# One conditioned block: convolution, linear-recurrence mixing and a gated feed-forward network

A Trainium2 kernel in Tile, and a series of changes to it. Each change is traced through the code, then its result is given.

The kernel processes 1024 tokens in two halves of 512 with channels on the partitions, and the recurrence runs in four quarters of 256. `project` streams its weights through `weight`, which splits each block into a high and a low part, and sums three matmuls per block into a PSUM bank. Convolution taps are generators advanced by `next(filler[0], None)` beside the projections, and some of their instructions are pinned with `tc.keep_in_program_order`. Intermediate blocks such as `mixed`, `ud`, `md`, `x1d` and `ad` pass through DRAM tiles. Order comes from data dependencies, from the slot count of each pool tag and from the scheduling priorities set around blocks of code.

## The inputs

The reference program's inputs, by name, type and shape:

~~~text
x: float32 [1, 1024, 1024]
c: float32 [1, 1024]
ada_w: float32 [1, 1024, 6144]
ada_b: float32 [1, 6144]
mix_pre_g: float32 [1, 1024]
mix_post_g: float32 [1, 1024]
w_in: float32 [1, 1024, 2848]
conv_dw_w: float32 [1, 31, 512]
conv_dw_b: float32 [1, 512]
conv_ln_g: float32 [1, 512]
conv_ln_b: float32 [1, 512]
rwkv_mu: float32 [1, 1824]
w0: float32 [1, 512]
w2: float32 [1, 64, 512]
a0: float32 [1, 512]
a2: float32 [1, 64, 512]
g2: float32 [1, 160, 512]
k_k: float32 [1, 512]
k_a: float32 [1, 512]
r_k: float32 [1, 8, 64]
lnx_g: float32 [1, 512]
lnx_b: float32 [1, 512]
w_out: float32 [1, 1024, 1024]
ffn_pre_g: float32 [1, 1024]
ffn_post_g: float32 [1, 1024]
w_up: float32 [1, 1024, 5632]
ffn_dw_w: float32 [1, 3, 5632]
ffn_dw_b: float32 [1, 5632]
w_down: float32 [1, 2816, 1024]
~~~

## The kernel

This version passes the check below. Parts that the changes do not touch are left out, as marked.

~~~python
import math
import numpy as np
import concourse.bass as bass
import concourse.tile as tile
from concourse import mybir
F32 = mybir.dt.float32
F32R = mybir.dt.float32r
AF = mybir.ActivationFunctionType
ALU = mybir.AluOpType
PSUM = bass.MemoryType.PSUM
DRAM = bass.MemoryType.DRAM
P = 128
D = 1024
T = 1024
HT = 512
NK = D // P
QT = HT // 2
CW = 512
NQ = 7
NFF = 2816
NU = NFF // P
NM = 2 * NU
KC = 31
DEC = math.exp(-0.5)
# ... lines 25 to 33 left out
NPV = _n
# ... lines 35 to 40 left out
NCC = _m
# ... lines 42 to 56 left out
def build(nc, tc, I, O):
    V, S, G, TE = nc.vector, nc.scalar, nc.gpsimd, nc.tensor
    cp = tc.alloc_tile_pool(name="const", bufs=1)
    wp = tc.alloc_tile_pool(name="w", bufs=3)
    dr = tc.alloc_tile_pool(name="dr", bufs=1, space=DRAM)
    hp = tc.alloc_tile_pool(name="hp", bufs=8)
    x0p = tc.alloc_tile_pool(name="x0p", bufs=1)
    def slot(pool, tag, name, n=HT, bufs=1, dt=F32):
        return pool.tile([P, n], dt, name=f"{tag}_{name}", tag=tag, bufs=bufs)
    x0 = [slot(x0p, "x", f"0_{k}", bufs=8) for k in range(NK)]
    pv = cp.tile([P, NPV], F32, name="pv")
    cst = cp.tile([P, NCC], F32, name="cst")
    w2a2 = cp.tile([P, 512], F32, name="w2a2")
    first = lambda: tc.high_priority(offset=1000000)
    with first():
        for k in range(NK):
# ... lines 73 to 75 left out
            if k == 5:
                nc.sync.dma_start(cst, I["cst"])
    def col(name, j=0, n=1):
        o = _cols[name] + j
        return pv[:, o:o + n]
    def cc(name, n):
        return cst[:, _cc[name]:_cc[name] + n]
# ... lines 83 to 86 left out
    EPS_RMS, EPS_LN, EPS_LNX = 1e-6, 1e-5, 64e-5
    small = cp.tile([P, 6], F32, name="small")
# ... lines 89 to 91 left out
    om = cp.tile([P, 15], F32, name="om")
    V.tensor_scalar(om, col("mu", 0, 15), -1.0, 1.0, ALU.mult, ALU.add)
    V.tensor_scalar(oka, col("k_a", 0, 4), -0.5, 1.0, ALU.mult, ALU.add)
    mod = cp.tile([P, 48], F32, name="mod")
    sc = cp.tile([P, 8], F32, name="sc")
# ... lines 97 to 103 left out
    carry_q = cp.tile([P, 15], F32, name="carry_q")
    carry_z = cp.tile([P, NM, 2], F32, name="carry_z")
    ps_pool = tc.alloc_tile_pool(name="ps", bufs=1, space=PSUM)
    def bank(name, tag="s", bufs={"m": 2, "s": 1, "w": 2, "c": 1, "y": 1, "v": 1}):
        return ps_pool.tile([P, 512], F32, name=name, tag=tag, bufs=bufs[tag])
    def weight(src, name, n=512, pool=wp, bufs=3, e=G):
        w = slot(pool, "w", name, n, bufs)
        nc.sync.dma_start(w, src)
        hi = slot(pool, "wh", name, n, bufs, F32R)
        S.copy(hi, w)
        lo = slot(pool, "wl", name, n, bufs, F32R)
        e.tensor_tensor(lo, w, hi.bitcast(F32), ALU.subtract)
        return hi, lo
    spare, rate = iter(()), 1
    def project(ps, src, x, name, n=P, k0=0, k1=None, *args):
        K = len(x)
        for k0 in range(k0, k1 or K, 4):
            kn = min(4, K - k0)
            wh, wl = weight(src[:, k0 * n:(k0 + kn) * n], f"{name}_{k0}", kn * n, *args)
            for _ in range(rate):
                next(spare, None)
            for k in range(k0, k0 + kn):
                o = slice((k - k0) * n, (k - k0 + 1) * n)
                xh, xl = x[k]
                TE.matmul(ps, wh[:, o], xh, start=k == 0, stop=False)
                TE.matmul(ps, wh[:, o], xl, start=False, stop=False)
                TE.matmul(ps, wl[:, o], xh, start=False, stop=k == K - 1)
    def rstd(acc, name, rhs, nh, scale, epsv, guard=None, tag="x", b="m", behind=False):
        cps = bank(f"c_{name}", b)
        accs = acc if isinstance(acc, list) else [acc]
        n = 4 * nh * len(accs)
        for i in range(4 * len(accs)):
            TE.matmul(cps[:, i * nh:(i + 1) * nh], accs[i // 4][:, i % 4 * P:(i % 4 + 1) * P], rhs, start=True, stop=True)
        return rstd_of(cps, name, n, scale, epsv, guard, tag, behind)
    def rstd_of(cps, name, n, scale, epsv, guard=None, tag="x", behind=False):
        r = cp.tile([P, n], F32, name=f"r_{name}", tag=f"rs{tag}", bufs=1 if n > 8 else 2)
        x = cp.tile([P, n], F32, name=f"rx_{name}", tag=f"rx{tag}", bufs=1)
        if guard is None:
            i = V.tensor_scalar(x, cps[:, :n], scale, epsv, ALU.mult, ALU.add)
            if behind:
                tc.keep_in_program_order(i)
        else:
            V.tensor_scalar(x, cps[:, :n], scale, guard * guard, ALU.mult, ALU.max)
        G.tensor_tensor(r, x, MHALF.broadcast_to([P, n]), ALU.pow)
        return r
    class Squares:
        def __init__(self, name, n, b):
            self.name, self.n, self.k, self.ps = name, n, 0, bank(f"c_{name}", b)
        def add(self, sq):
            for i in range(2):
                TE.matmul(self.ps[:, i:i + 1], sq[:, i * P:(i + 1) * P], ones, start=self.k == 0 and i == 0,
                          stop=self.k == self.n - 1 and i == 1, skip_group_check=True)
            self.k += 1
        def rstd(self):
            return rstd_of(self.ps, self.name, 2, 1.0 / D, EPS_RMS)
    def bcast(r, name, nh, rx=None, b="m"):
        rb = bank(f"rb_{name}", b)
        nt = 4 if nh > 1 else r.shape[1]
        if nh > 1:
            rx = rx.rearrange("p (a j) -> p a j", a=4)
            S.copy(rx.rearrange("p a (h j) -> p (a h) j", h=nh), r.unsqueeze(2).broadcast_to([P, 4 * nh, P // nh]))
        for tt in range(nt):
            lt = rx[:, tt] if nh > 1 else r[:, tt:tt + 1].broadcast_to([P, P])
            TE.matmul(rb[:, tt * P:(tt + 1) * P], lt, ident, start=True, stop=True)
        return rb
    def sumsq(tiles, name, pool):
        acc = slot(pool, "xa", name)
        for k, t in enumerate(tiles):
            sq = acc if k == 0 else slot(pool, "sq", f"{name}{k}", bufs=2)
            S.activation(sq, t, AF.Square, bias=ZERO)
            if k:
                V.tensor_tensor(acc, acc, sq, ALU.add)
        return acc
    def h_slot(name, dt=F32R):
        return slot(hp, "hl", name, HT, 9, dt)
    def modulate(x, g, b, name, e=None):
        hh = slot(hp, "hh", name, HT, 8, F32R)
        S.activation(x, x, AF.Identity, scale=g, bias=b)
        S.copy(hh, x)
        hl = h_slot(name)
        (e or G).tensor_tensor(hl, x, hh.bitcast(F32), ALU.subtract)
        return hh, hl
    def load_h(src, name):
        x = h_slot(f"x{name}", F32)
        nc.sync.dma_start(x, src)
        return x
    with first():
        rb = bcast(rstd(sumsq(x0, "x0", x0p), "x0", ones, 1, 1.0 / D, EPS_RMS), "x0", 1)
    gm = mod[:, 8:16]
    def ada_cols(j, src, name, pool, tag, bufs, apool, atag, b="m", share=()):
        acc = slot(apool, atag, name, bufs=2 if share else 1)
        accs = [acc]
        for k in range(NK):
            w = slot(pool, tag, f"ad{name}_{k}", bufs=bufs)
            nc.sync.dma_start(w, src[k])
            if k % 8 in share:
                t = slot(apool, atag + "s", f"{name}_{k}", bufs=4)
                S.activation(t, w, AF.Identity, scale=sc[:, k:k + 1], bias=ZERO)
                if len(accs) == 1:
                    accs.append(t)
                else:
                    G.tensor_tensor(accs[1], accs[1], t, ALU.add)
            elif k == 0:
                V.tensor_scalar(acc, w, sc[:, 0:1], None, ALU.mult)
            else:
                V.scalar_tensor_tensor(acc, w, sc[:, k:k + 1], acc, ALU.mult, ALU.add)
            yield
        ps = bank(f"adr{name}", b)
        if share:
            V.tensor_tensor(acc, acc, accs[1], ALU.add)
        for m in range(4):
            TE.matmul(ps[:, m:m + 1], acc[:, m * P:(m + 1) * P], ones, start=True, stop=True)
        V.tensor_tensor(mod[:, j:j + 4], ps[:, 0:4], col("ada_b", j, 4), ALU.add)
    def ada_rest(groups, slab, ahead, last, b):
        todo = [(g, z, k) for g in groups for z in range(2) for k in range(NK)]
        tiles = {}
        def fetch(i):
            if i < len(todo):
                g, z, k = todo[i]
                tiles[i] = slab(i, f"adb{g}{z}_{k}")
                nc.sync.dma_start(tiles[i], I["ada2"][g, z, k])
        for i in range(ahead):
            fetch(i)
        for i, (g, z, k) in enumerate(todo):
            fetch(i + ahead)
            w, name = tiles.pop(i), f"b{g}{z}"
            if k == 0:
                acc = bank(f"ad{name}", b)
                V.tensor_scalar(acc, w, sc[:, 0:1], None, ALU.mult)
            else:
                o = last(name) if k == NK - 1 else acc
                V.scalar_tensor_tensor(o, w, sc[:, k:k + 1], acc, ALU.mult, ALU.add)
            if k == NK - 1:
                j = 16 + 8 * g + 4 * z
                ps = bank(f"adr{name}")
                for m in range(4):
                    TE.matmul(ps[:, m:m + 1], o[:, m * P:(m + 1) * P], ones, start=True, stop=True)
                V.tensor_tensor(mod[:, j:j + 4], ps[:, 0:4], col("ada_b", j, 4), ALU.add)
            yield
    h = [None] * NK
    started = {}
    def start(z):
        for part in (1, 0):
            j = part * 8 + 4 * z
            for _ in ada_cols(j, I["ada1"][part, z], f"a{part}{z}", x0p, "aw", 16, x0p, "aa", share=(2, 5)):
                pass
            if part == 1:
                V.scalar_tensor_tensor(gm[:, 4 * z:4 * z + 4], mod[:, j:j + 4], 1.0, col("mix_pre_g", 4 * z, 4), ALU.add, ALU.mult)
        for k in range(4 * z, 4 * z + 4):
            i = V.tensor_tensor(x0[k], x0[k], rb, ALU.mult)
            if z:
                tc.keep_in_program_order(i)
        for k in range(4 * z, 4 * z + 4):
            h[k] = modulate(x0[k], gm[:, k:k + 1], mod[:, k:k + 1], f"0_{k}", (V, G)[k % 2])
    with first():
        start(0)
    for i, (m, tag) in enumerate(zip((8, 10, 11, 12, 13, 14), "svwwcy")):
        started[m] = bank(f"p_first{m}", tag)
        project(started[m], I["w_in"][m], h, f"first{m}", P, 0, 4, x0p, 6, (G, V)[i % 2])
    nc.sync.dma_start(w2a2, I["w2a2"])
    with first():
        start(1)
    x0p.release()
    cv = tc.alloc_tile_pool(name="cv", bufs=1, side="right")
    rw = tc.alloc_tile_pool(name="rw", bufs=1, reuse_waits="tile")
    wk = tc.alloc_tile_pool(name="wk", bufs=1, reuse_waits="tile")
    tmp_pool = [rw]
    filler = [iter(())]
    def tmp(name, n=HT, dt=F32):
        return tmp_pool[0].tile([P, HT + 2], dt, name=f"q_{name}", tag="q", bufs=NQ)[:, :n]
    H0, H1 = slice(0, 64), slice(64, 128)
    HS = ((H0, 0), (H1, 1))
    mixed = [[dr.tile([P, HT], F32, name=f"mx{half}_{k}") for k in range(8)] for half in range(2)]
    sd = [dr.tile([2, 4, 8, 64, 64], F32, name=f"sd{i}") for i in range(2)]
    def in_tile(h, m, name, n=P):
        k0 = 4 if m in started else 0
        ps = started.pop(m) if k0 else bank(f"p_{name}", "m")
        project(ps[:n], I["w_in"][m] if n == P else I["w_inl"], h, name, n, k0)
        return ps
# ... lines 283 to 296 left out
    ud = [[dr.tile([P, HT], F32, name=f"u{half}_{ct}") for ct in range(4)] for half in range(2)]
    def glu(h, half, ct):
        pg = in_tile(h, 2 * ct + 1, f"ug{half}_{ct}")
        sg = tmp(f"sg{half}_{ct}")
        S.activation(sg, pg, AF.Tanh, scale=0.5, bias=ZERO)
        pu = in_tile(h, 2 * ct, f"u{half}_{ct}")
        u = tmp(f"u{half}_{ct}")
        V.scalar_tensor_tensor(u, sg, 1.0, pu, ALU.add, ALU.mult)
        nc.sync.dma_start(ud[half][ct], u)
        next(filler[0], None)
    def conv(half, accs, taps):
        cw = lambda ct, k: col("conv_w", ct * KC + k)
        def load(ct):
            u = slot(cv, "cu3" if ct == 3 else "cu", f"{half}_{ct}", 30 + HT)
            if half == 0:
                G.memset(u[:, 0:30], 0.0)
            else:
                nc.sync.dma_start(u[:, 0:30], ud[0][ct][:, HT - 30:])
            nc.sync.dma_start(u[:, 30:], ud[half][ct])
            accs[ct] = slot(cv, f"cacc{ct}", f"{half}_{ct}")
            return u
        def vector():
            for ct in range(3):
                u, acc = load(ct), bank(f"cv{half}_{ct}", "v")
                yield V.tensor_scalar(acc, u[:, 0:HT], cw(ct, 0), col("conv_b", ct), ALU.mult, ALU.add)
                for k in range(1, KC):
                    o = accs[ct] if k == KC - 1 else acc
                    yield V.scalar_tensor_tensor(o, u[:, k:k + HT], cw(ct, k), acc, ALU.mult, ALU.add)
        def scalar():
            u, acc = load(3), accs[3]
            yield S.activation(acc, u[:, 0:HT], AF.Identity, scale=cw(3, 0), bias=col("conv_b", 3))
            for k in range(1, KC):
                t = slot(cv, "ctmp", f"{half}_{k}", bufs=2)
                i = S.activation(t, u[:, k:k + HT], AF.Identity, scale=cw(3, k), bias=ZERO)
                G.tensor_tensor(acc, acc, t, ALU.add)
                yield i
        v, s = vector(), scalar()
        n = 0
        while n < 3 * KC:
            for j in range(taps):
                i = next(v, None)
                if i is not None and j == 0:
                    tc.keep_in_program_order(i)
                if n % 3 == 0:
                    i = next(s, None)
                    if i is not None:
                        tc.keep_in_program_order(i)
                n += 1
            yield
    def conv_norm(accs, half, b):
        s = slot(cv, "cu", f"s{half}", 30 + HT)[:, :HT]
        V.tensor_tensor(s, accs[0], accs[1], ALU.add)
        V.tensor_tensor(s, s, accs[2], ALU.add)
        V.tensor_tensor(s, s, accs[3], ALU.add)
        mean = bank(f"cm{half}", b)
        TE.matmul(mean, nmean, s, start=True, stop=True)
        s2 = slot(cv, "cu3", f"s2{half}", 30 + HT)[:, :HT]
        for ct in range(4):
            V.tensor_tensor(accs[ct], accs[ct], mean, ALU.add)
            sq = s2 if ct == 0 else slot(cv, "ctmp", f"sq{half}_{ct}", bufs=2)
            S.activation(sq, accs[ct], AF.Square, bias=ZERO)
            if ct:
                G.tensor_tensor(s2, s2, sq, ALU.add)
        rb = bcast(rstd(s2, f"cv{half}", ones, 1, 1.0 / CW, EPS_LN, tag="c", b=b), f"cv{half}", 1, b=b)
        for ct in range(4):
            V.tensor_tensor(accs[ct], accs[ct], rb, ALU.mult)
            t = slot(cv, "ctmp", f"th{half}_{ct}", bufs=2)
            S.activation(t, accs[ct], AF.Tanh, scale=col("ln_g", ct), bias=col("ln_b", ct))
            S.activation(accs[ct], accs[ct], AF.Identity, scale=col("ln_g", ct), bias=col("ln_b", ct))
            V.scalar_tensor_tensor(accs[ct], t, 1.0, accs[ct], ALU.add, ALU.mult)
            if half:
                nc.sync.dma_start(mixed[half][ct], accs[ct])
    def lora(h, half):
        la = rw.tile([P, HT], F32, name=f"la{half}", tag="la", bufs=2)
        shifted(in_tile(h, 8, f"la{half}"), half, 12, la)
        S.activation(la[:64], la[:64], AF.Tanh, bias=ZERO[:64])
        return la
    def split_in(x, hh, hl):
        S.copy(hh, x)
        V.tensor_tensor(hl, x, hh.bitcast(F32), ALU.subtract)
        return hh, hl
    def split3(t, x, low):
        S.copy(t, x)
        V.tensor_tensor(t[low], x[low], t[low].bitcast(F32), ALU.subtract)
    gated = [[dr.tile([P, HT], F32, name=f"gt{half}_{p}") for p in range(4)] for half in range(2)]
    def gate_in(h, half):
# ... lines 383 to 394 left out
    def gate_out(parts, half):
# ... lines 396 to 398 left out
        nc.sync.dma_start(g2b, I["g2b"])
        w3 = slot(wp, "wh", f"g23{half}", HT, 3, F32R)[:96]
        split3(w3, g2b, slice(64, 96))
        for p in range(4):
            gb = bank(f"gt{half}{p}", "m")
            o = slice(p * P, (p + 1) * P)
            TE.matmul(gb, wh[:, o], gh, start=True, stop=False)
            TE.matmul(gb, wh[:, o], gl, start=False, stop=False)
            TE.matmul(gb, wl[:, o], gh, start=False, stop=False)
            TE.matmul(gb, w3[:, o], e3, start=False, stop=True)
            t = tmp(f"gt{half}_{p}")
            S.copy(t, gb)
            nc.sync.dma_start(gated[half][p], t)
    v3 = lambda t: t.rearrange("p (c t) -> p c t", c=8)
    flat = lambda t: t.rearrange("p i t -> p (i t)")
    bmask = lambda m, r, k: m[r].unsqueeze(1).broadcast_to([m[r].shape[0], k, 64])
    def shared_slot(tag, name):
        return slot(cv, tag, name).rearrange("p (i t) -> p i t", i=2)
    def v_tiles(half):
        new = lambda q, g: rw.tile([P, 2, QT], F32, name=f"v{2 * half + q}{g}", tag="v", bufs=5)
        t = {(q, g): new(q, g) for q, g in ((0, 0), (0, 1), (1, 0), (1, 1))}
        return [[t[q, g] for q in range(2)] for g in range(2)]
    def in_group(h, half, g, v):
        def new(x, q):
            if half == 0 and g == q == 1:
                return shared_slot({"k": "cacc1", "r": "cacc3"}[x], f"{x}{half}{g}")
            return rw.tile([P, 2, QT], F32, name=f"{x}{2 * half + q}{g}", tag=x, bufs=3)
        kvr = [[new("k", q) for q in range(2)], v, [new("r", q) for q in range(2)]]
        for i in range(2):
            p = 2 * g + i
            for x in range(3):
                shifted(in_tile(h, 10 + 3 * p + x, f"{'kvr'[x]}{half}{p}"), half, (4, 8, 0)[x] + p, [t[:, i] for t in kvr[x]])
        return kvr
    kvd = [[dr.tile([P, 2, 2, QT], F32, name=f"{x}d{g}") for x in "kvr"] for g in range(2)]
    def group_out(h, g):
        for i in range(2):
            p = 2 * g + i
            for x in range(3):
                t = tmp(f"{'kvr'[x]}1{p}")
                shifted(in_tile(h, 10 + 3 * p + x, f"{'kvr'[x]}1{p}"), 1, (4, 8, 0)[x] + p, t)
                nc.sync.dma_start(kvd[g][x][:, :, i], t.rearrange("p (q t) -> p q t", q=2))
    def group_back(q, g):
        kvr = []
        for x in range(3):
            t = rw.tile([P, 2, QT], F32, name=f"{'kvr'[x]}{q}{g}", tag="kvr"[x], bufs=(3, 5, 3)[x])
            nc.sync.dma_start(t, kvd[g][x][:, q % 2])
            kvr.append({q % 2: t})
        return kvr
    class Group:
        pass
    def prep(q, g, kvr, la, pcs, sa):
        s = Group()
        s.q, s.g, s.n = q, g, f"{q}{g}"
        n = s.n
        k, v, r_ = (flat(t[q % 2]) for t in kvr)
        s.v = v
        pairs = [(2 * g + i, slice(i * QT, (i + 1) * QT)) for i in range(2)]
        las = la[:, (q % 2) * QT:(q % 2 + 1) * QT]
        pw, pa = bank(f"w{n}"), bank(f"a{n}")
        cs = slot(rw, "einv", f"cs{n}")
        a_ = slot(rw, "a", n)
        for p, o in pairs:
            for ps, r in ((pw, H0), (pa, H1)):
                TE.matmul(ps[:, o], w2a2[r, p * P:(p + 1) * P], las[r], start=True, stop=True)
        for p, o in pairs:
            S.activation(cs[:, o], pw[:, o], AF.Tanh, scale=0.5, bias=col("w0", p))
# ... lines 465 to 468 left out
        ep = rw.tile([P, 8, 65], F32, name=f"ep{n}", tag="ep", bufs=1)
# ... lines 470 to 486 left out
        two = lambda name, sh: [wk.tile([P, 4] + sh, F32, name=f"{name}{x}{n}", tag=f"{name}{x}", bufs=3 + x) for x in range(2)]
# ... lines 488 to 491 left out
        bk = wk.tile([P, 8, 2, 64], F32, name=f"bk{n}", tag="bk", bufs=2)
# ... lines 493 to 507 left out
        s.bv = dr.tile([P, HT], F32, name=f"bvd{n}", tag="bvd", bufs=4)
        nc.sync.dma_start(s.bv, bv)
        s.at = at = wk.tile([P, 8, 64], F32, name=f"at{n}", tag="at", bufs=4)
# ... lines 511 to 531 left out
    def inverse(q, sa, sdg):
        ab = wk.tile([P, 272], F32, name=f"ab{q}", tag="rsb", bufs=1)
# ... lines 534 to 537 left out
        dp = wk.tile([P, 528], F32, name=f"dm{q}", tag="dm", bufs=1)
# ... lines 539 to 541 left out
        def blocks(t, n):
            v = t.rearrange("p (b x) -> p b x", x=17 * n)[:, :, 0:16 * n]
            return v.rearrange("p b (s t) -> p b s t", t=16)[:, :, :, 0:n]
# ... lines 545 to 574 left out
    def merge(gs, sdg):
        for s in gs:
            s.dd = dd = wk.tile([P, 2, 8, 64], F32, name=f"dd{s.n}", tag="bk", bufs=2)
# ... lines 578 to 595 left out
    def values(q, c, gs):
        uv = wk.tile([P, 4, 2, 64], F32, name=f"uv{q}_{c}", tag="uv", bufs=2)
        vb = bank(f"vb{q}_{c}", "w")[:, 0:256].rearrange("p (j i) -> p j i", j=4)
        for s in gs:
            for i in range(2):
                t = s.v[:, i * QT + c * 64:i * QT + (c + 1) * 64]
                TE.matmul(vb[H1, 2 * s.g + i], t[H0], cblk[H0, 0:64], start=True, stop=True)
                TE.matmul(vb[H0, 2 * s.g + i], t[H1], cblk[H1, 64:128], start=True, stop=True)
        for r, x in ((H1, 0), (H0, 1)):
            S.copy(uv[r, :, x, :], vb[r])
        return uv
    def chain(q, gs, pcs, zv):
        if zv is None:
            zv = wk.tile([P, 4, 2, 64], F32, name="zv0", tag="zv", bufs=2)
            for r, hh in HS:
                V.memset(zv[r, :, hh, :], 0.0)
        ys = rw.tile([P, 4, QT], F32, name=f"ys{q}", tag="ys", bufs=1)
        nx = values(q, 0, gs)
        for c in range(4):
            uv = nx
            for r, x in ((H1, 0), (H0, 1)):
                S.copy(zv[r, :, x, :], uv[r, :, x, :])
            last = q == 3 and c == 3
            if not last:
                zn = wk.tile([P, 4, 2, 64], F32, name=f"zv{q}_{c}", tag="zv", bufs=2)
                for r, hh in HS:
                    G.tensor_tensor(zn[r, :, hh, :], zv[r, :, hh, :], pcs[r, :, c].unsqueeze(2).broadcast_to([64, 4, 64]), ALU.mult)
            x = c // 2
            jobs = [(s, 2 * s.g + i, i * 4 + c, i * 2 + c % 2) for s in gs for i in range(2)]
            cb = bank(f"ch{q}_{c}", "c").rearrange("p (x i t) -> p x i t", x=2, i=4)
            yb = bank(f"y{q}_{c}", "y").rearrange("p (x i t) -> p x i t", x=2, i=4)
            rs = wk.tile([P, 272], F32, name=f"rs{q}_{c}", tag="rsb", bufs=1)[:, 0:256].rearrange("p (i t) -> p i t", i=4)
            for s, j, ci, d in jobs:
                for r, hh in HS:
                    TE.matmul(cb[r, 0, j], s.rkp[x][:, d, 1 + hh, :], zv[:, j, hh, :], start=True, stop=True)
            V.tensor_copy(rs[H0], cb[H0, 0])
            S.copy(rs[H1], cb[H1, 0])
            for s, j, ci, d in jobs:
                for r, hh in HS:
                    TE.matmul(cb[r, 1, j], s.wt[r, ci], rs[r, j], start=True, stop=True)
            if c < 3:
                nx = values(q, c + 1, gs)
            V.tensor_copy(uv[H0, :, 0, :], cb[H0, 1])
            S.copy(uv[H1, :, 1, :], cb[H1, 1])
            if not last:
                for s, j, ci, d in jobs:
                    for r, hh in HS:
                        TE.matmul(yb[r, 0, j], s.bkt[x][:, d, r], uv[:, j, hh, :], start=True, stop=True)
                for r, hh in HS:
                    V.tensor_tensor(zn[r, :, hh, :], yb[r, 0], zn[r, :, hh, :], ALU.add)
            for s, j, ci, d in jobs:
                for r, hh in HS:
                    TE.matmul(yb[r, 1, j], uv[:, j, hh, :], s.mq[x][:, d, hh, :], start=j == 0, stop=False, skip_group_check=True)
            for s, j, ci, d in jobs:
                for r, hh in HS:
                    TE.matmul(yb[r, 1, j], zv[r, j, hh, :], s.rkp[x][r, d, 0, :], start=False, stop=j == 3, skip_group_check=True)
            S.copy(ys[:, :, c * 64:(c + 1) * 64], yb[:, 1])
            if not last:
                zv = zn
        return ys, zv
# ... lines 656 to 677 left out
    x1d = [[dr.tile([P, HT], F32, name=f"x1{half}_{k}") for k in range(8)] for half in range(2)]
    gpm, gf, gpf = mod[:, 16:24], mod[:, 32:40], mod[:, 40:48]
    def gains():
        V.tensor_tensor(gpm, mod[:, 16:24], col("mix_post_g", 0, 8), ALU.mult)
        V.scalar_tensor_tensor(gf, mod[:, 32:40], 1.0, col("ffn_pre_g", 0, 8), ALU.add, ALU.mult)
    def mix_in(half):
        xs = [load_h(mixed[half][k], f"o{half}{k}") for k in range(8)]
        return [split_in(x, slot(hp, "hh", f"o{half}{k}", HT, 8, F32R), h_slot(f"o{half}{k}")) for k, x in enumerate(xs)]
    mtags = ("ctmp", "ctmp", "cu", "cu3", "cacc0", "cacc1", "cacc2", "cacc3")
    def mix_in_q(q, hl):
        o = slice(q * QT, (q + 1) * QT)
        for k in range(4, 8):
            x = tmp(f"mi{q}{k}", QT)
            nc.sync.dma_start(x, mixed[0][k][:, o])
            hh, lo = hl[k]
            split_in(x, hh[:, o], lo[:, o])
    def out_proj_q(q, hl, ms):
        o = slice(q * QT, (q + 1) * QT)
        sums = Squares(f"m0{q}", 8, "v")
        for m in range(8):
            ps = bank(f"o0{q}{m}", "m")[:, :QT]
            project(ps, I["w_out"][m], [(hh[:, o], lo[:, o]) for hh, lo in hl], f"o0{q}{m}", P, 0, None, wp, 3, (G, V)[m % 2])
            t = ms[m][:, o]
            S.copy(t, ps)
            sq = tmp(f"sqm{q}{m}", QT)
            S.activation(sq, t, AF.Square, bias=ZERO)
            sums.add(sq)
        return sums
    def channel_in_q(q, sums, hl, ms):
        o = slice(q * QT, (q + 1) * QT)
        rb = bcast(sums.rstd(), f"m0{q}", 1, b="c")[:, :QT]
        sums = Squares(f"f0{q}", 4, "y")
        xs = []
        for k in range(8):
            while len(xs) < min(k + 3, 8):
                xs.append(tmp(f"xr0{q}_{len(xs)}", QT))
                nc.sync.dma_start(xs[-1], I["xT"][0, len(xs) - 1][:, o])
            t = ms[k][:, o]
            V.scalar_tensor_tensor(t, t, gpm[:, k:k + 1], rb, ALU.mult, ALU.mult)
            (V, G)[k % 2].tensor_tensor(t, t, xs[k], ALU.add)
            nc.sync.dma_start(x1d[0][k][:, o], t)
            sq = tmp(f"sqf{q}{k}", QT)
            S.activation(sq, t, AF.Square, bias=ZERO)
            if k % 2:
                V.tensor_tensor(sq, sq, before, ALU.add)
                sums.add(sq)
            before = sq
        rb = bcast(sums.rstd(), f"f0{q}", 1, b="c")[:, :QT]
        for k, (hh, lo) in enumerate(hl):
            t, g, b = ms[k][:, o], gf[:, k:k + 1], mod[:, 24 + k:25 + k]
            V.scalar_tensor_tensor(t, t, g, rb, ALU.mult, ALU.mult)
            if k % 2:
                S.activation(t, t, AF.Identity, bias=b)
                S.copy(hh[:, o], t)
                G.tensor_tensor(lo[:, o], t, hh[:, o].bitcast(F32), ALU.subtract)
            else:
                S.activation(hh[:, o], t, AF.Identity, bias=b)
                V.scalar_tensor_tensor(lo[:, o], t, b, hh[:, o].bitcast(F32), ALU.add, ALU.subtract)
    def acts_in(j):
        x = slot(fa, "ax", f"{j}", bufs=3)
        nc.sync.dma_start(x, ad[j])
        return split_in(x, slot(fa, "ah", f"0_{j}", HT, NU, F32R), slot(fa, "al", f"0_{j}", HT, NU, F32R))
    md = [[dr.tile([P, HT], F32, name=f"md{half}_{m}") for m in range(8)] for half in range(2)]
    def square_sum(acc, x, k, name):
        if k == 0:
            acc = tmp(f"acc{name}")
            S.activation(acc, x, AF.Square, bias=ZERO)
        else:
            sq = tmp(f"sq{name}{k}")
            S.activation(sq, x, AF.Square, bias=ZERO)
            V.tensor_tensor(acc, acc, sq, ALU.add)
        return acc
    def x_rstd(half):
        acc = cp.tile([P, 8], F32, name=f"xacc{half}")
# ... lines 752 to 756 left out
        x = cp.tile([P, 4], F32, name=f"rx_x{half}")
        r = cp.tile([P, 4], F32, name=f"r_x{half}")
# ... lines 759 to 761 left out
        return r
    def out_proj(half, ins):
        acc = None
        for m in range(8):
            ps = bank(f"o{half}{m}", "m")
            project(ps, I["w_out"][m], ins, f"o{half}{m}")
            t = tmp(f"m{half}_{m}")
            S.copy(t, ps)
            nc.sync.dma_start(md[half][m], t)
            acc = square_sum(acc, t, m, f"o{half}")
        return acc
    def channel_in(half, acc, b):
        rb = bcast(rstd(acc, f"m{half}", ones, 1, 1.0 / D, EPS_RMS, b=b), f"m{half}", 1, b=b)
        ts = [load_h(md[half][k], f"f{half}_{k}") for k in range(8)]
        xs = []
        for k in range(8):
            while len(xs) < min(k + 4, 8):
                xs.append(tmp(f"xr{half}_{len(xs)}"))
                nc.sync.dma_start(xs[-1], I["xT"][half, len(xs) - 1])
            t = ts[k]
            V.scalar_tensor_tensor(t, t, gpm[:, k:k + 1], rb, ALU.mult, ALU.mult)
            (V, G)[half == 0 and k % 2].tensor_tensor(t, t, xs[k], ALU.add)
            nc.sync.dma_start(x1d[half][k], t)
            acc = square_sum(acc, t, k, f"f{half}")
        rb = bcast(rstd(acc, f"f{half}", ones, 1, 1.0 / D, EPS_RMS, b=b), f"f{half}", 1, b=b)
        for t in ts:
            V.tensor_tensor(t, t, rb, ALU.mult)
        return [modulate(t, gf[:, k:k + 1], mod[:, 24 + k:25 + k], f"f{half}_{k}") for k, t in enumerate(ts)]
# ... lines 790 to 803 left out
    def edges():
        fw = col("ffn_w", 0, 3 * NM).rearrange("p (m k) -> p m k", k=3)
        t = tmp("edge", NM)
        V.tensor_tensor(t, carry_z[:, :, 1], fw[:, :, 1], ALU.mult)
        for k in range(2):
            V.tensor_tensor(carry_z[:, :, k], carry_z[:, :, k], fw[:, :, 0], ALU.mult)
        V.tensor_tensor(carry_z[:, :, 0], carry_z[:, :, 0], t, ALU.add)
    ad = [dr.tile([P, HT], F32, name=f"act{j}") for j in range(NU)]
    def up(h, half, at=lambda j: None):
        acts = []
        for j in range(NU):
            at(j)
            g_ = up_tile(h, half, j)
            t = tmp(f"th{half}_{j}")
            S.activation(t, g_, AF.Tanh, bias=ZERO)
            V.scalar_tensor_tensor(g_, t, 1.0, g_, ALU.add, ALU.mult)
            v_ = up_tile(h, half, NU + j)
            V.tensor_tensor(g_, g_, v_, ALU.mult)
            if half == 0:
                nc.sync.dma_start(ad[j], g_)
            else:
                ah = slot(fa, "ah", f"{half}_{j}", HT, NU, F32R)
                al = slot(fa, "al", f"{half}_{j}", HT, NU, F32R)
                S.copy(ah, g_)
                V.tensor_tensor(al, g_, ah.bitcast(F32), ALU.subtract)
                acts.append((ah, al))
        return acts
    def down(acts, half):
        fs, xs = [], []
        acc = slot(mo, "xa", f"d{half}")
        for m in range(8):
            ps = bank(f"d{half}{m}", "m")
            project(ps, I["w_down"][m], acts, f"dn{half}{m}")
            t = slot(mo, "mo", f"f{half}_{m}", bufs=8)
            sq = acc if m == 0 else tmp(f"sqd{half}{m}")
            S.activation(sq, ps, AF.Square, bias=ZERO)
            V.tensor_scalar(t, ps, gpf[:, m:m + 1], None, ALU.mult)
            if m:
                V.tensor_tensor(acc, acc, sq, ALU.add)
            fs.append(t)
            xs.append(slot(fa, "x1", f"{half}_{m}", bufs=8))
            nc.sync.dma_start(xs[-1], x1d[half][m])
        return half, acc, fs, xs
    def down_end(half, acc, fs, xs, behind=False):
        rb = bcast(rstd(acc, f"d{half}", ones, 1, 1.0 / D, EPS_RMS, b="s", behind=behind), f"d{half}", 1, b="s")
        rs = slot(fa, "rs", f"{half}")
        S.copy(rs, rb)
        for k in range(8):
            if k % 3 == 2:
                G.tensor_tensor(fs[k], fs[k], rs, ALU.mult)
                G.tensor_tensor(fs[k], fs[k], xs[k], ALU.add)
            elif half:
                p = bank(f"fp{k}", "w" if k % 2 else "m")
                V.tensor_tensor(p, fs[k], rb, ALU.mult)
                V.tensor_tensor(fs[k], p, xs[k], ALU.add)
            else:
                V.tensor_tensor(fs[k], fs[k], rb, ALU.mult)
                V.tensor_tensor(fs[k], fs[k], xs[k], ALU.add)
            (S if half and k % 2 else nc.sync).dma_start(O["out"][half, k], fs[k])
    sas = [dr.tile([4, 8, 64, 64], F32, name=f"sa{i}") for i in range(2)]
    def unit(q, kvrs, la, before=None):
        pcs = wk.tile([P, 4, 4], F32, name=f"pc{q}", tag="pc", bufs=2)
        gs = [prep(q, g, kvrs[g], la, pcs, sas[q % 2]) for g in range(2)]
        inverse(q, sas[q % 2], sd[q % 2])
        if before:
            with first():
                finish(q - 1, *before)
        merge(gs, sd[q % 2])
        return gs, pcs
    la = lora(h, 0)
    vt = v_tiles(0)
    kvrs = [in_group(h, 0, 0, vt[0])]
    ctags = ("ctmp", "cu", "ctmp", "cu3", "cacc0")
    spare = ada_rest(range(3), lambda i, n: slot(cv, ctags[i % 5], n, 30 + HT if ctags[i % 5][:2] == "cu" else HT,
                                                 2 if ctags[i % 5] == "ctmp" else 1)[:, :HT],
                     4, lambda n: slot(cv, "cacc2", n), "v")
    kvrs.append(in_group(h, 0, 1, vt[1]))
    zero = tmp("zero", HT)
    V.memset(zero, 0.0)
    for i in range(2):
# ... lines 884 to 887 left out
    gates = gate_in(h, 0)
    with first():
        u0 = unit(0, kvrs, la)
        ys, zv = chain(0, *u0, None)
# ... lines 892 to 901 left out
    for x in xs:
        V.tensor_tensor(x, x, rb, ALU.mult)
    h = [modulate(x, gm[:, k:k + 1], mod[:, k:k + 1], f"1_{k}") for k, x in enumerate(xs)]
    for _ in spare:
        pass
    accs = [None] * 4
    rate = 1
# ... lines 909 to 915 left out
        glu(h, 1, ct)
        if ct == 0:
            gate_out(gates, 1)
    for _ in filler[0]:
        pass
    with first():
        conv_norm(accs, 0, "v")
    gains()
    h = [(slot(hp, "hh", f"o0{k}", HT, 8, F32R), h_slot(f"o0{k}")) for k in range(8)]
    with first():
        for k in range(4):
            split_in(accs[k], *h[k])
    ms = [slot(cv, t, f"m{m}", 30 + HT if t[:2] == "cu" else HT, 2 if t == "ctmp" else 1)[:, :HT] for m, t in enumerate(mtags)]
    with tc.high_priority(offset=500000):
        mix_in_q(0, h)
        sums = out_proj_q(0, h, ms)
        mix_in_q(1, h)
    with first():
        channel_in_q(0, sums, h, ms)
    with tc.high_priority(offset=500000):
        sums = out_proj_q(1, h, ms)
    with first():
        channel_in_q(1, sums, h, ms)
    ys, zv = chain(2, *u2, zv)
    u3 = unit(3, [group_back(3, g) for g in range(2)], la, (u2[0], ys))
    ys, zv = chain(3, *u3, zv)
    finish(3, u3[0], ys)
    accs = [None] * 4
    filler[0] = conv(1, accs, 3)
    def between(j):
        nonlocal spare
        if j == 8:
            spare = ada_rest((3,), lambda i, n: slot(rw, "k", n, bufs=3), 2, lambda n: slot(cv, "cacc2", n), "c")
        if j == 18:
            conv_norm(accs, 1, "s")
    up(h, 0, between)
    V.tensor_tensor(gpf, mod[:, 40:48], col("ffn_post_g", 0, 8), ALU.mult)
    oin = mix_in(1)
    cv.release()
    wk.release()
    rw.release()
    mo = tc.alloc_tile_pool(name="mo", bufs=1, side="right", reuse_waits="tile")
    fa = tc.alloc_tile_pool(name="fa", bufs=1, reuse_waits="tile")
    tmp_pool[0] = fa
    acc = out_proj(1, oin)
    acts = [acts_in(j) for j in range(NU)]
    h = channel_in(1, acc, "s")
    edges()
    d0 = down(acts, 0)
    acts = up(h, 1, lambda j: j == 2 and down_end(*d0, behind=True))
    down_end(*down(acts, 1))
    for pool in (fa, mo, ps_pool, hp, dr, wp, cp):
        pool.release()
def layout(inp):
    a = {k: np.asarray(v) for k, v in inp.items()}
    c = np.ascontiguousarray
    vec = lambda v: v.reshape(-1, P).T
    mu = a["rwkv_mu"][0]
    mu = np.concatenate([vec(mu[:1664 + 128]), np.pad(np.tile(mu[1792:], 3), (0, 32)).reshape(P, 1)], 1)
    taps = lambda w: w.reshape(w.shape[0], -1, P).transpose(2, 1, 0).reshape(P, -1)
    pv = np.concatenate([
        vec(a["c"][0]), vec(a["ada_b"][0]), vec(a["mix_pre_g"][0]), vec(a["mix_post_g"][0]),
        vec(a["ffn_pre_g"][0]), vec(a["ffn_post_g"][0]), taps(a["conv_dw_w"][0]),
        vec(a["conv_dw_b"][0]), vec(a["conv_ln_g"][0]), vec(a["conv_ln_b"][0]), mu,
        vec(a["w0"][0]), vec(a["a0"][0]), vec(a["k_k"][0]), vec(a["k_a"][0]),
        vec(a["r_k"][0].reshape(-1)), vec(a["lnx_g"][0]), vec(a["lnx_b"][0]),
        taps(a["ffn_dw_w"][0]), vec(a["ffn_dw_b"][0])], 1)
    mt = lambda w: w.reshape(w.shape[0] // P, P, -1, P).transpose(2, 1, 0, 3).reshape(-1, P, w.shape[0])
    w_in = a["w_in"][0]
    cols = []
    for t in range(4):
        cols += [t, 4 + t]
    cols += [20, 21]
    for p in range(4):
        cols += [12 + p, 16 + p, 8 + p]
    win = mt(w_in[:, :22 * P])[cols]
    winl = w_in[:, 22 * P:].reshape(8, P, 1, 32).transpose(1, 0, 2, 3).repeat(3, 2).reshape(P, 768)
    ada = a["ada_w"][0]
    am = ada.reshape(8, P, 6, 2, HT).transpose(2, 3, 0, 1, 4)
    ada1, ada2 = am[:2], am[2:]
    return {
        "pv": c(pv), "cst": constants(),
        "w2a2": c(np.concatenate([a["w2"][0], a["a2"][0]], 0)),
        "g2a": c(a["g2"][0][:128]), "g2b": np.tile(a["g2"][0][128:], (3, 1)),
        "xT": c(a["x"][0].T.reshape(8, P, 2, HT).transpose(2, 0, 1, 3)),
        "xR": c(a["x"][0][HT:].reshape(4, P, 2, HT)), "ada1": c(ada1), "ada2": c(ada2), "w_in": c(win), "w_inl": c(winl),
        "w_out": c(mt(a["w_out"][0])), "w_up": c(mt(a["w_up"][0])),
        "w_down": c(mt(a["w_down"][0])),
    }
def kernel(**inputs):
    import concourse.bacc as bacc
    from concourse.bass_utils import run_bass_kernel_spmd
    arrays = layout(inputs)
    nc = bacc.Bacc("TRN2", target_bir_lowering=False, num_devices=1)
    I = {n: nc.dram_tensor(n, a.shape, mybir.dt.from_np(a.dtype), kind="ExternalInput").ap() for n, a in arrays.items()}
    O = {"out": nc.dram_tensor("out", (2, 8, P, HT), F32, kind="ExternalOutput").ap()}
    with tile.TileContext(nc, schedule_with_timeline_sim=True) as tc:
        build(nc, tc, I, O)
    r = run_bass_kernel_spmd(nc, [arrays], core_ids=[0])
    o = np.asarray(r.results[0]["out"])
    return np.ascontiguousarray(o.transpose(0, 3, 1, 2).reshape(1, T, D))
~~~

## The check

Each version is built for the chip and then run in the instruction-level simulator with its race detector on. The run must end, and the outputs must be finite and agree with the reference within bounds. A version can fail by a data race (a PSUM bank conflict among them), a semaphore race, a deadlock, NaN or inf, wrong values, a read of memory that it has not written, or a refusal by the build. The simulator fills memory that was never written with NaN and refuses most reads of bytes that still belong to an earlier tile. Tile gives a tile its slot at its first write; tiles of one tag take their slots in the order in which the code first writes them, while other ready work may be reordered; a deadlock over slots is found when the kernel is built.

## Change 1, to the kernel above

~~~diff
--- before.py
+++ after.py
@@ -849,17 +849,10 @@
         rs = slot(fa, "rs", f"{half}")
         S.copy(rs, rb)
         for k in range(8):
-            if k % 3 == 2:
-                G.tensor_tensor(fs[k], fs[k], rs, ALU.mult)
-                G.tensor_tensor(fs[k], fs[k], xs[k], ALU.add)
-            elif half:
-                p = bank(f"fp{k}", "w" if k % 2 else "m")
-                V.tensor_tensor(p, fs[k], rb, ALU.mult)
-                V.tensor_tensor(fs[k], p, xs[k], ALU.add)
-            else:
-                V.tensor_tensor(fs[k], fs[k], rb, ALU.mult)
-                V.tensor_tensor(fs[k], fs[k], xs[k], ALU.add)
-            (S if half and k % 2 else nc.sync).dma_start(O["out"][half, k], fs[k])
+            e = G if k % 3 == 2 else V
+            e.tensor_tensor(fs[k], fs[k], rs if e is G else rb, ALU.mult)
+            e.tensor_tensor(fs[k], fs[k], xs[k], ALU.add)
+            nc.sync.dma_start(O["out"][half, k], fs[k])
     sas = [dr.tile([4, 8, 64, 64], F32, name=f"sa{i}") for i in range(2)]
     def unit(q, kvrs, la, before=None):
         pcs = wk.tile([P, 4, 4], F32, name=f"pc{q}", tag="pc", bufs=2)
@@ -919,23 +912,12 @@
     for _ in filler[0]:
         pass
     with first():
-        conv_norm(accs, 0, "v")
+        conv_norm(accs, 0, "c")
     gains()
-    h = [(slot(hp, "hh", f"o0{k}", HT, 8, F32R), h_slot(f"o0{k}")) for k in range(8)]
+    with tc.high_priority(offset=500000):
+        acc = out_proj(0, mix_in(0))
     with first():
-        for k in range(4):
-            split_in(accs[k], *h[k])
-    ms = [slot(cv, t, f"m{m}", 30 + HT if t[:2] == "cu" else HT, 2 if t == "ctmp" else 1)[:, :HT] for m, t in enumerate(mtags)]
-    with tc.high_priority(offset=500000):
-        mix_in_q(0, h)
-        sums = out_proj_q(0, h, ms)
-        mix_in_q(1, h)
-    with first():
-        channel_in_q(0, sums, h, ms)
-    with tc.high_priority(offset=500000):
-        sums = out_proj_q(1, h, ms)
-    with first():
-        channel_in_q(1, sums, h, ms)
+        h = channel_in(0, acc, "m")
     ys, zv = chain(2, *u2, zv)
     u3 = unit(3, [group_back(3, g) for g in range(2)], la, (u2[0], ys))
     ys, zv = chain(3, *u3, zv)
@@ -961,9 +943,8 @@
     acts = [acts_in(j) for j in range(NU)]
     h = channel_in(1, acc, "s")
     edges()
-    d0 = down(acts, 0)
-    acts = up(h, 1, lambda j: j == 2 and down_end(*d0, behind=True))
-    down_end(*down(acts, 1))
+    down(acts, 0)
+    down(up(h, 1), 1)
     for pool in (fa, mo, ps_pool, hp, dr, wp, cp):
         pool.release()
 def layout(inp):
~~~

The change drops the quarter-wise output projection of half 0 for `out_proj(0, mix_in(0))` and `channel_in(0, acc, "m")`, moves that half's `conv_norm` to bank `"c"`, and simplifies the final loop and its calls. Two things are to be checked: whether every block of `O["out"]` is written after the two `down` calls, and whether `mixed[0][0]` to `mixed[0][3]` are written before `mix_in(0)` loads them.

`down` only returns `half, acc, fs, xs`. The store `dma_start(O["out"][half, k], fs[k])` stands in `down_end`. The diff simplifies that loop and then drops both calls of `down_end`, leaving `down(acts, 0)` and `down(up(h, 1), 1)`. None of the 16 blocks of `O["out"]` gets a store, which is a fault that shows at the end.

`conv_norm` guards `nc.sync.dma_start(mixed[half][ct], accs[ct])` with `if half:`. For half 0 the branch is skipped for all four `ct`, and the results stay in `accs`. The removed lines took them from there with `split_in(accs[k], *h[k])`, while `mix_in_q` loaded only `range(4, 8)`. Now `mix_in(0)` calls `load_h` for `k` 0 to 7.

Its first load reads `mixed[0][0]`, 128 × 512 DRAM values that were never written and that the simulator holds as NaN. This load belongs to half 0's projection, well before the outputs are compared, so it is met before the missing stores.

Verdict: it produces NaN or inf.

Result: the version produced NaN or inf.

~~~text
NonfiniteError: mx0_0_466 has 65536 nan elements, 100%
~~~

## Change 2, to the kernel above

~~~diff
--- before.py
+++ after.py
@@ -139,9 +139,7 @@
         r = cp.tile([P, n], F32, name=f"r_{name}", tag=f"rs{tag}", bufs=1 if n > 8 else 2)
         x = cp.tile([P, n], F32, name=f"rx_{name}", tag=f"rx{tag}", bufs=1)
         if guard is None:
-            i = V.tensor_scalar(x, cps[:, :n], scale, epsv, ALU.mult, ALU.add)
-            if behind:
-                tc.keep_in_program_order(i)
+            V.tensor_scalar(x, cps[:, :n], scale, epsv, ALU.mult, ALU.add)
         else:
             V.tensor_scalar(x, cps[:, :n], scale, guard * guard, ALU.mult, ALU.max)
         G.tensor_tensor(r, x, MHALF.broadcast_to([P, n]), ALU.pow)
~~~

The change removes the program-order pin that `rstd_of` put on its `V.tensor_scalar` when `behind` is set, leaving the argument unused. Two things are to be checked: whether the slots of bank `"s"` and of tags `"mo"` and `"rs"` are freed without a cycle when that instruction may move among those of `up(h, 1)`, and whether it still follows the matmuls into `c_d0`.

Bank `"s"` has one slot. `c_d0` takes it, and `rb_d0` follows once `V.tensor_scalar` has read it. That instruction needs only `c_d0` and the slot of `rx_d0`, nothing from `up(h, 1)`. `rb_d0` is freed by `S.copy(rs, rb)` and six vector products. The eight `"mo"` slots are freed by half 0's output stores, and the one `"rs"` slot by the gpsimd products at `k` 2 and 5. The second `down` and `down_end`, which want these slots again, are written later. Each wait leads to earlier code, and dropping a pin only removes an ordering edge, so no circle can form.

With one accumulator, `range(4 * len(accs))` gives four matmuls into columns 0 to 3 of `cps`. `V.tensor_scalar` reads `cps[:, :n]` with `n` equal to 4. That is a tracked read after write, so a semaphore orders it with or without a pin. The Trainium skill's PSUM page says that an increment attached to a matmul fires on its completion.

Verdict: it passes the check.

Result: the version passed the check.

## Change 3, to the kernel above

~~~diff
--- before.py
+++ after.py
@@ -315,8 +315,26 @@
             nc.sync.dma_start(u[:, 30:], ud[half][ct])
             accs[ct] = slot(cv, f"cacc{ct}", f"{half}_{ct}")
             return u
-        def vector():
-            for ct in range(3):
+        def tensor(cts):
+            for ct in cts:
+                u, ps = load(ct), bank(f"cd{half}_{ct}", "m")
+                uh = slot(cv, "ctmp", f"uh{half}_{ct}", 30 + HT, 2, F32R)
+                ul = slot(cv, "ctmp", f"ul{half}_{ct}", 30 + HT, 2, F32R)
+                S.copy(uh, u)
+                G.tensor_tensor(ul, u, uh.bitcast(F32), ALU.subtract)
+                for k0 in range(0, KC, 4):
+                    kn = min(4, KC - k0)
+                    wh, wl = weight(I["cdiag"][ct][:, k0 * P:(k0 + kn) * P], f"cd{half}_{ct}_{k0}", kn * P)
+                    for k in range(k0, k0 + kn):
+                        o, t = slice((k - k0) * P, (k - k0 + 1) * P), slice(k, k + HT)
+                        TE.matmul(ps, wh[:, o], uh[:, t], start=k == 0, stop=False)
+                        TE.matmul(ps, wh[:, o], ul[:, t], start=False, stop=False)
+                        TE.matmul(ps, wl[:, o], uh[:, t], start=False, stop=k == KC - 1)
+                    if k0 + kn == KC:
+                        S.activation(accs[ct], ps, AF.Identity, scale=0.5, bias=col("conv_b", ct))
+                    yield
+        def vector(cts):
+            for ct in cts:
                 u, acc = load(ct), bank(f"cv{half}_{ct}", "v")
                 yield V.tensor_scalar(acc, u[:, 0:HT], cw(ct, 0), col("conv_b", ct), ALU.mult, ALU.add)
                 for k in range(1, KC):
@@ -326,11 +344,21 @@
             u, acc = load(3), accs[3]
             yield S.activation(acc, u[:, 0:HT], AF.Identity, scale=cw(3, 0), bias=col("conv_b", 3))
             for k in range(1, KC):
-                t = slot(cv, "ctmp", f"{half}_{k}", bufs=2)
+                t = slot(cv, "ctmp", f"{half}_{k}", 30 + HT, 2)[:, :HT]
                 i = S.activation(t, u[:, k:k + HT], AF.Identity, scale=cw(3, k), bias=ZERO)
                 G.tensor_tensor(acc, acc, t, ALU.add)
                 yield i
-        v, s = vector(), scalar()
+        if half == 0:
+            v = vector(range(3))
+            for n in range(100):
+                vs = [next(v, None) for j in range(taps)]
+                if n in (3, 8):
+                    for _ in tensor([c for c in range(3, 4) if (c == 3) == (n == 3)]):
+                        pass
+                if n > 8 and vs[-1] is None:
+                    return
+                yield
+        v, s = vector(range(3)), scalar()
         n = 0
         while n < 3 * KC:
             for j in range(taps):
@@ -353,14 +381,14 @@
         s2 = slot(cv, "cu3", f"s2{half}", 30 + HT)[:, :HT]
         for ct in range(4):
             V.tensor_tensor(accs[ct], accs[ct], mean, ALU.add)
-            sq = s2 if ct == 0 else slot(cv, "ctmp", f"sq{half}_{ct}", bufs=2)
+            sq = s2 if ct == 0 else slot(cv, "ctmp", f"sq{half}_{ct}", 30 + HT, 2)[:, :HT]
             S.activation(sq, accs[ct], AF.Square, bias=ZERO)
             if ct:
                 G.tensor_tensor(s2, s2, sq, ALU.add)
         rb = bcast(rstd(s2, f"cv{half}", ones, 1, 1.0 / CW, EPS_LN, tag="c", b=b), f"cv{half}", 1, b=b)
         for ct in range(4):
             V.tensor_tensor(accs[ct], accs[ct], rb, ALU.mult)
-            t = slot(cv, "ctmp", f"th{half}_{ct}", bufs=2)
+            t = slot(cv, "ctmp", f"th{half}_{ct}", 30 + HT, 2)[:, :HT]
             S.activation(t, accs[ct], AF.Tanh, scale=col("ln_g", ct), bias=col("ln_b", ct))
             S.activation(accs[ct], accs[ct], AF.Identity, scale=col("ln_g", ct), bias=col("ln_b", ct))
             V.scalar_tensor_tensor(accs[ct], t, 1.0, accs[ct], ALU.add, ALU.mult)
@@ -415,7 +443,7 @@
     def shared_slot(tag, name):
         return slot(cv, tag, name).rearrange("p (i t) -> p i t", i=2)
     def v_tiles(half):
-        new = lambda q, g: rw.tile([P, 2, QT], F32, name=f"v{2 * half + q}{g}", tag="v", bufs=5)
+        new = lambda q, g: rw.tile([P, 2, QT], F32, name=f"v{2 * half + q}{g}", tag="v", bufs=4)
         t = {(q, g): new(q, g) for q, g in ((0, 0), (0, 1), (1, 0), (1, 1))}
         return [[t[q, g] for q in range(2)] for g in range(2)]
     def in_group(h, half, g, v):
@@ -440,7 +468,7 @@
     def group_back(q, g):
         kvr = []
         for x in range(3):
-            t = rw.tile([P, 2, QT], F32, name=f"{'kvr'[x]}{q}{g}", tag="kvr"[x], bufs=(3, 5, 3)[x])
+            t = rw.tile([P, 2, QT], F32, name=f"{'kvr'[x]}{q}{g}", tag="kvr"[x], bufs=(3, 4, 3)[x])
             nc.sync.dma_start(t, kvd[g][x][:, q % 2])
             kvr.append({q % 2: t})
         return kvr
@@ -874,7 +902,7 @@
     vt = v_tiles(0)
     kvrs = [in_group(h, 0, 0, vt[0])]
     ctags = ("ctmp", "cu", "ctmp", "cu3", "cacc0")
-    spare = ada_rest(range(3), lambda i, n: slot(cv, ctags[i % 5], n, 30 + HT if ctags[i % 5][:2] == "cu" else HT,
+    spare = ada_rest(range(3), lambda i, n: slot(cv, ctags[i % 5], n, HT if ctags[i % 5] == "cacc0" else 30 + HT,
                                                  2 if ctags[i % 5] == "ctmp" else 1)[:, :HT],
                      4, lambda n: slot(cv, "cacc2", n), "v")
     kvrs.append(in_group(h, 0, 1, vt[1]))
@@ -925,7 +953,7 @@
     with first():
         for k in range(4):
             split_in(accs[k], *h[k])
-    ms = [slot(cv, t, f"m{m}", 30 + HT if t[:2] == "cu" else HT, 2 if t == "ctmp" else 1)[:, :HT] for m, t in enumerate(mtags)]
+    ms = [slot(cv, t, f"m{m}", HT if t[:4] == "cacc" else 30 + HT, 2 if t == "ctmp" else 1)[:, :HT] for m, t in enumerate(mtags)]
     with tc.high_priority(offset=500000):
         mix_in_q(0, h)
         sums = out_proj_q(0, h, ms)
@@ -990,6 +1018,10 @@
         cols += [12 + p, 16 + p, 8 + p]
     win = mt(w_in[:, :22 * P])[cols]
     winl = w_in[:, 22 * P:].reshape(8, P, 1, 32).transpose(1, 0, 2, 3).repeat(3, 2).reshape(P, 768)
+    cw = a["conv_dw_w"][0].reshape(KC, 4, P)
+    cdiag = np.zeros((4, P, KC, P), np.float32)
+    cdiag[:, np.arange(P), :, np.arange(P)] = cw.transpose(2, 1, 0)
+    cdiag = cdiag.reshape(4, P, KC * P)
     ada = a["ada_w"][0]
     am = ada.reshape(8, P, 6, 2, HT).transpose(2, 3, 0, 1, 4)
     ada1, ada2 = am[:2], am[2:]
@@ -998,7 +1030,7 @@
         "w2a2": c(np.concatenate([a["w2"][0], a["a2"][0]], 0)),
         "g2a": c(a["g2"][0][:128]), "g2b": np.tile(a["g2"][0][128:], (3, 1)),
         "xT": c(a["x"][0].T.reshape(8, P, 2, HT).transpose(2, 0, 1, 3)),
-        "xR": c(a["x"][0][HT:].reshape(4, P, 2, HT)), "ada1": c(ada1), "ada2": c(ada2), "w_in": c(win), "w_inl": c(winl),
+        "cdiag": cdiag, "xR": c(a["x"][0][HT:].reshape(4, P, 2, HT)), "ada1": c(ada1), "ada2": c(ada2), "w_in": c(win), "w_inl": c(winl),
         "w_out": c(mt(a["w_out"][0])), "w_up": c(mt(a["w_up"][0])),
         "w_down": c(mt(a["w_down"][0])),
     }
~~~

The change computes channel tile 3 of half 0's convolution on the tensor engine with diagonal weights `cdiag`, widens the `ctmp` slots, and cuts tag `v` to four slots. Two things are to be checked: whether four `v` slots cover the tiles live between `v_tiles(0)` and the last `group_back`, and whether `cdiag` with `scale=0.5` gives the sum that the `conv_w` taps gave.

Tag `v` needs two tiles per quarter. `v_tiles(0)` makes those of quarters 0 and 1, four tiles for four slots, and `group_back` adds two for each later quarter. A quarter's tiles are read in `prep` and in `values`, and `unit` calls `finish(q - 1, *before)` with the `ys` of `chain`. All code of quarter q−2 therefore precedes the `group_back` of quarter q, and four slots suffice. Both `new` and `group_back` now give 4, so the counts agree.

`cdiag` holds tap k of channel p in row p, column `k * P + p`. A matmul computes `lhsT.T @ rhs`, so each tap adds its weight times `u[p, k + t]`. Eight weight groups cover 31 taps, with `start` only at `k == 0`, and the last slice ends at column 542, the width of `uh`. `glu` stores (tanh(pg/2) + 1)·pu, twice sigmoid(pg)·pu. `scale=0.5` undoes the factor and `conv_b` is added whole, so `accs[3]` is the convolution of the gated values. The taps of the passing kernel read the same doubled `u`, so they must give this sum too, with their factor of one half in lines left out.

Verdict: it passes the check.

Result: the version passed the check.

## Change 4, on top of change 3

This one passes the check and is taken as given; a later change starts from it.

~~~diff
--- before.py
+++ after.py
@@ -349,13 +349,16 @@
                 G.tensor_tensor(acc, acc, t, ALU.add)
                 yield i
         if half == 0:
-            v = vector(range(3))
+            v = vector(range(2))
             for n in range(100):
-                vs = [next(v, None) for j in range(taps)]
+                for j in range(taps):
+                    i = next(v, None)
+                    if i is not None and j == 0:
+                        tc.keep_in_program_order(i)
                 if n in (3, 8):
-                    for _ in tensor([c for c in range(3, 4) if (c == 3) == (n == 3)]):
+                    for _ in tensor([c for c in range(2, 4) if (c == 3) == (n == 3)]):
                         pass
-                if n > 8 and vs[-1] is None:
+                if n > 8 and i is None:
                     return
                 yield
         v, s = vector(range(3)), scalar()
~~~

## Change 5, on top of change 3

~~~diff
--- before.py
+++ after.py
@@ -349,11 +349,13 @@
                 G.tensor_tensor(acc, acc, t, ALU.add)
                 yield i
         if half == 0:
-            v = vector(range(3))
+            v = vector(range(2))
             for n in range(100):
                 vs = [next(v, None) for j in range(taps)]
+                if vs[0] is not None:
+                    tc.keep_in_program_order(vs[0])
                 if n in (3, 8):
-                    for _ in tensor([c for c in range(3, 4) if (c == 3) == (n == 3)]):
+                    for _ in tensor([c for c in range(2, 4) if (c == 3) == (n == 3)]):
                         pass
                 if n > 8 and vs[-1] is None:
                     return
~~~

The change moves channel tile 2 of half 0's convolution to the tensor engine at step 8 and pins `vs[0]` after all of the step's taps are issued. Two things are to be checked: whether pinning `vs[0]` after later vector instructions leaves an order that can be scheduled, and whether tile 1's `cu` slot can be released for tile 2's load without a cycle.

In `vector`, every tap of a tile after its first reads the `acc` that the tap before it wrote, for tile 0 in bank `cv0_0`. The list comprehension issues all of a step's taps, and only then is `tc.keep_in_program_order(vs[0])` called. A pin sets its instruction behind the last other vector instruction issued before the call, and the other pins printed are set before another instruction of the same engine is issued. In step 0, with more than one tap a step, tap 0 must now follow the step's last tap, while that tap needs the `acc` begun by tap 0. Neither can issue.

Tag `cu` has one slot, held by tile 0 until its 31 taps have read it. None of them runs, so the slot is never freed. Tile 1's `G.memset(u[:, 0:30], 0.0)` waits for it, and so does tile 2's load. Without that load `S.copy(uh, u)` has no input and no matmul into `cd0_2` starts. Three of its weight groups take the three `wh` slots, and the fourth `S.copy(hi, w)` waits for matmuls that wait for `uh`. The kernel deadlocks.

Verdict: it deadlocks.

Result: the version deadlocked.

~~~text
DeadlockException: Deadlock detected!
Tile cu_0_1_3474 (needed by I-3475, InstMemset from kernel.py::312) is waiting for a slot of tag 'cu' of pool 'cv' (bufs=1); all of that tag's slots are held by cu_0_0_3309.
Tile dm3_6724 (needed by I-6725, InstMemset from kernel.py::569) is waiting for a slot of tag 'dm' of pool 'wk' (bufs=1); all of that tag's slots are held by dm2_4470.
Tile wh_cd0_2_12_3941 (needed by I-3942, InstTensorCopy from kernel.py::113) is waiting for a slot of tag 'wh' of pool 'w' (bufs=3); all of that tag's slots are held by wh_cd0_2_0_3887, wh_cd0_2_4_3905, wh_cd0_2_8_3923.
Tile w_cd0_2_24_3993 (needed by I-3994, InstDMACopy from kernel.py::111) is waiting for a slot of tag 'w' of pool 'w' (bufs=3); all of that tag's slots are held by w_cd0_2_12_3939, w_cd0_2_16_3957, w_cd0_2_20_3975.
[cut]
~~~

## Change 6, on top of change 4

~~~diff
--- before.py
+++ after.py
@@ -349,14 +349,14 @@
                 G.tensor_tensor(acc, acc, t, ALU.add)
                 yield i
         if half == 0:
-            v = vector(range(2))
+            v = vector(range(3))
             for n in range(100):
                 for j in range(taps):
                     i = next(v, None)
                     if i is not None and j == 0:
                         tc.keep_in_program_order(i)
                 if n in (3, 8):
-                    for _ in tensor([c for c in range(2, 4) if (c == 3) == (n == 3)]):
+                    for _ in tensor([c for c in range(3, 4) if (c == 3) == (n == 3)]):
                         pass
                 if n > 8 and i is None:
                     return
~~~

The change returns channel tile 2 of half 0's convolution to the vector engine, leaving tile 3 on the tensor engine and keeping the first-tap pin. Two things are to be checked: whether the pinned taps can wait for the `cu` and `"v"` slots of three successive tiles without a cycle, and whether the generator issues all 93 vector taps and tile 3 before `conv_norm` reads `accs`.

`vector(range(3))` loads tile 0, issues its 31 taps, and only then loads tile 1, and after that tile 2. Tag `cu` and bank `"v"` have one slot each. The last reader of a tile's `u` and `acc` is its tap 30, which writes `accs[ct]` under a tag that differs for each tile, `cacc0` to `cacc2`. That tap stands in the code before the next tile's `load` and `bank`. Each pin is called directly after `next(v, None)`, so it sets the tap behind a vector instruction issued earlier, never behind a later tap of its own chain. Tile 3 uses `cu3` and finishes within one step. All these waits lead back to earlier code, so no circle closes.

The loop returns only when `n > 8 and i is None`, when the generator has given all 3 × 31 = 93 taps. Even at one tap per step that fits in `range(100)`. The comprehension gives `[3]` at `n == 3` and is empty at 8. `for _ in filler[0]: pass` drains the generator before `conv_norm(accs, 0, "v")`, which then reads four complete tiles.

Verdict: it passes the check.

Result: the version passed the check.

## Change 7, on top of change 3

~~~diff
--- before.py
+++ after.py
@@ -349,13 +349,13 @@
                 G.tensor_tensor(acc, acc, t, ALU.add)
                 yield i
         if half == 0:
-            v = vector(range(3))
+            v, t = vector(range(2)), tensor(range(2, 4))
             for n in range(100):
                 vs = [next(v, None) for j in range(taps)]
-                if n in (3, 8):
-                    for _ in tensor([c for c in range(3, 4) if (c == 3) == (n == 3)]):
-                        pass
-                if n > 8 and vs[-1] is None:
+                if vs[0] is not None:
+                    tc.keep_in_program_order(vs[0])
+                done = next(t, 0) == 0
+                if done and vs[-1] is None:
                     return
                 yield
         v, s = vector(range(3)), scalar()
~~~

The change computes channel tiles 2 and 3 of half 0's convolution on the tensor engine, one weight group per filler step beside the vector taps, and pins `vs[0]`. Two things are to be checked: whether tiles 0, 2 and 1 can take the single `cu` slot in written order without a cycle through the pinned taps and `"m"` banks, and whether `uh` and `ul` get `ctmp` slots for both tiles.

In step 0 `vector` loads tile 0 into the one `cu` slot. `tensor(range(2, 4))` then loads tile 2, whose tag is also `cu`, since only `ct == 3` takes `cu3`. That load waits for tile 0's 31 taps. The step's taps are all issued before `tc.keep_in_program_order(vs[0])`, so the pin sets `vs[0]` behind `vs[-1]`. With more than one tap a step, `vs[-1]` reads the `acc` that starts at `vs[0]`, so neither issues and the slot stays held.

Tile 2's `S.copy(uh, u)` then has no input, and `cd0_2` gets no first matmul. `in_tile` banks of tag `"m"` written after it must wait, and waiting weights fill the three `wh` slots. The pin of step 0 stops the taps.

For `ctmp`, `uh` and `ul` fill both slots. Tile 3's pair follows tile 2's last matmuls in the same generator, so two slots would suffice, but tile 2 never starts.

Verdict: it deadlocks.

Result: the version deadlocked.

~~~text
DeadlockException: Deadlock detected!
Tile cu_0_2_3322 (needed by I-3323, InstMemset from kernel.py::312) is waiting for a slot of tag 'cu' of pool 'cv' (bufs=1); all of that tag's slots are held by cu_0_0_3309.
Tile ep21_4307 (needed by I-4308, InstMemset from kernel.py::498) is waiting for a slot of tag 'ep' of pool 'rw' (bufs=1); all of that tag's slots are held by ep20_4181.
Tile wh_cd0_2_4_3402 (needed by I-3403, InstTensorCopy from kernel.py::113) is waiting for a slot of tag 'wh' of pool 'w' (bufs=3); all of that tag's slots are held by wh_cd0_2_0_3333, wh_k10_0_3354, wh_k10_4_3372.
Tile w_cd0_2_8_3469 (needed by I-3470, InstDMACopy from kernel.py::111) is waiting for a slot of tag 'w' of pool 'w' (bufs=3); all of that tag's slots are held by w_cd0_2_4_3400, w_v10_0_3421, w_v10_4_3439.
[cut]
~~~
